# A change to a kernel

A Trainium2 kernel in raw Bass. Each change is traced through the code before it is run; then its result is given, and at the end why.

## The inputs

From the reference program:

~~~python
D_MODEL = 1024
BATCH = 1
SEQ = 256
DEPTH = 1
MEM_LEN = 256
ATT_HEADS = 8
ATT_HEAD_DIM = 64
ATT_WIDTH = ATT_HEADS * ATT_HEAD_DIM
MOBA_BLOCK = 256
MOBA_TOPK = 3
QUERY_CHUNK = 32
REL_BUCKETS = 32
REL_MAX_DIST = 128
CONV_WIDTH = D_MODEL // 2
CONV_K = 3
XATT_HEADS = 4
XATT_HEAD_DIM = 128
XATT_WIDTH = XATT_HEADS * XATT_HEAD_DIM
N_BRANCH = 3
N_EXPERTS = 32
TOP_K = 4
D_EXPERT = D_MODEL
SWIGLU_LIMIT = 7.0
SWIGLU_ALPHA = 1.702
ROUTE_BLOCK = 128
EPS = 1e-5
NEG = -1e30
IN_COLS = 3 * ATT_WIDTH + 3 * CONV_WIDTH + XATT_WIDTH + N_BRANCH * D_MODEL
kernel_name = "hybrid_moba_shortconv_xattn_moe"
_drawn_inputs = setup_inputs
def setup_inputs(seed: int = 0) -> dict:
    key = jax.random.key(seed)
    ks = jax.random.split(key, 24)
    f32 = jnp.float32
    L = DEPTH
    def nrm(k, shape, fan_in):
        return jax.random.normal(k, shape, f32) * (fan_in ** -0.5)
    def gain(k, shape):
        return 1.0 + 0.05 * jax.random.normal(k, shape, f32)
    return {
        "x": jax.random.normal(ks[0], (BATCH, SEQ, D_MODEL), f32),
        "mem": jax.random.normal(ks[1], (BATCH, MEM_LEN, D_MODEL), f32),
        "rel_bias": 0.3 * jax.random.normal(ks[2], (REL_BUCKETS, ATT_HEADS), f32),
        "norm_mix_g": gain(ks[3], (L, D_MODEL)),
        "w_in": nrm(ks[4], (L, D_MODEL, IN_COLS), D_MODEL),
        "b_gate": 0.1 * jax.random.normal(ks[5], (L, N_BRANCH, D_MODEL), f32),
        "conv_w": nrm(ks[6], (L, CONV_K, CONV_WIDTH), CONV_K),
        "norm_mem_g": gain(ks[7], (L, D_MODEL)),
        "w_mem_kv": nrm(ks[8], (L, D_MODEL, 2 * XATT_WIDTH), D_MODEL),
        "w_br_att": nrm(ks[9], (L, ATT_WIDTH, D_MODEL), ATT_WIDTH),
        "w_br_conv": nrm(ks[10], (L, CONV_WIDTH, D_MODEL), CONV_WIDTH),
        "w_br_xatt": nrm(ks[11], (L, XATT_WIDTH, D_MODEL), XATT_WIDTH),
        "w_out": nrm(ks[12], (L, D_MODEL, D_MODEL), D_MODEL),
        "norm_ffn_g": gain(ks[13], (L, D_MODEL)),
        "w_router": nrm(ks[14], (L, D_MODEL, N_EXPERTS), D_MODEL),
        "b_router": 0.01 * jax.random.normal(ks[15], (L, N_EXPERTS), f32),
        "w_gu": nrm(ks[16], (L, N_EXPERTS, D_MODEL, 2 * D_EXPERT), D_MODEL),
        "b_gu": 0.01 * jax.random.normal(ks[17], (L, N_EXPERTS, 2 * D_EXPERT), f32),
        "w_down": nrm(ks[18], (L, N_EXPERTS, D_EXPERT, D_MODEL), D_EXPERT),
        "b_down": 0.01 * jax.random.normal(ks[19], (L, N_EXPERTS, D_MODEL), f32),
        "norm_final_g": gain(ks[20], (D_MODEL,)),
    }
def setup_inputs(seed=0):
    import zlib
    import numpy as np
    out = dict(_drawn_inputs(seed))
    spreads = {}
    factors = {'norm_mem_g': 3.748, 'b_router': 3.136, 'b_gu': 8.0, 'b_down': 8.0}
    for name, (base, spread) in spreads.items():
        noise = np.random.default_rng([zlib.crc32(name.encode()), seed]).standard_normal(out[name].shape)
        drawn = base * np.exp(spread * noise) if base else spread * noise
        out[name] = __import__('jax').numpy.asarray(drawn.astype(out[name].dtype))
    for name, factor in factors.items():
        out[name] = (out[name] * factor).astype(out[name].dtype)
    return out
~~~

## The kernel

This version passes the check below. Parts that the changes do not touch are left out, as marked.

~~~python
import concourse.bass as bass
from concourse import mybir
import numpy as np
import math
from contextlib import ExitStack
P = 128
D = 1024
S = 256
M = 256
ATT_H, ATT_D = 8, 64
X_H, X_D = 4, 128
CONV = 512
E = 32
TOPK = 4
BUCKETS = 32
MAX_DIST = 128
EPS = 1e-5
NEG = -1e30
LIMIT = 7.0
ALPHA = 1.702
F = D
KC = D // P
TT = S // P
SLOTS = 64
PASSES = S // SLOTS
STEPS = PASSES * E
TOEP = 3 * P - 1
RING = 16
PIECE = 2048
DRING = 4
IN_ORDER = 4
QA, KA, VA, CB, CC, CU, QX, GL = 0, 512, 1024, 1536, 2048, 2560, 3072, 3584
PROJ = ([("w_mem_kv", 256 * j) for j in range(4)]
        + [("w_in", col + 256 * j) for col in (QA, KA, VA, CC, CU, QX, CB) for j in range(2)])
BRANCHES = [(1, "w_br_conv"), (0, "w_br_att"), (2, "w_br_xatt")]
GROUPS = [(b, w, half) for b, w in BRANCHES for half in range(2)]
N_PROJ = len(PROJ)
FIRST_HEAD = N_PROJ - ATT_H
N_MIX = N_PROJ + 3 * len(GROUPS) + 4
FIRST_CONV = PROJ.index(("w_in", CU))
HEADS = ATT_H + X_H
MIX_RING = 12
def merged_tile(n):
    return GROUPS[n // 2][2] * 4 + (n % 2) * 2
def mixer_slot(p):
    return (p + 8 - (N_MIX - MIX_RING)) % MIX_RING
def mixer_loads(p):
    return sum(mixer_slot(q) == mixer_slot(p) for q in range(p + 1))
def loads_before(slot):
    return sum(mixer_slot(q) == slot for q in range(N_MIX))
C_ID, C_TRI, C_SLOT, C_HALF, C_PICK = 0, P, 2 * P, 3 * P, 4 * P
C_KEPT = C_PICK + STEPS + 1
def shape_constants():
    c = np.zeros((P, C_KEPT + P), np.float32)
    r = np.arange(P)
    c[:, C_ID:C_ID + P] = np.eye(P)
    c[:, C_TRI:C_TRI + P] = np.triu(np.ones((P, P)), 1)
    c[:, C_SLOT:C_SLOT + P] = np.tile(np.arange(SLOTS), 2)[None]
    c[:, C_HALF:C_HALF + P] = (r[:, None] % (2 * E) // E) == (r[None] // SLOTS)
    c[:, C_PICK:C_KEPT] = (r[:, None] % E) == (np.arange(STEPS + 1)[None] % E)
    c[:, C_KEPT:] = np.eye(P)[::-1]
# ... lines 62 to 73 left out
def trunk_layer(nc, a, out, scratch):
    ctx = ExitStack()
    with ctx:
        build(nc, a, out, scratch, ctx)
def build(nc, a, out, scratch, ctx):
# ... lines 79 to 82 left out
    ALU = mybir.AluOpType
    ACT = mybir.ActivationFunctionType
    AX = mybir.AxisListType
    def sb(name, shape, dt=fp32):
        return nc.alloc_sbuf_tensor(name, shape, dt)
    at_of = {}
    def region(name, shape):
        tensor = sb(name, shape)
        at_of[name] = nc.sbuf_base - 4 * math.prod(shape[1:])
        return tensor
    def rounded(name, shape, where, at):
        return nc.alloc_sbuf_tensor_at(name, shape, fp32r, offset=at_of[where] + 4 * at)
    ring = region("ring", [P, RING, PIECE])
# ... lines 96 to 98 left out
    region_r = region("region_r", [P, 6152])
    scaT = [rounded("scaT0", [P, TT, P], "region_r", 256), rounded("scaT1", [P, TT, P], "region_r", 5000)]
    sel = rounded("sel", [P, P], "region_r", 5256)
    b_parts = rounded("b_parts", [P, 1024], "region_r", 2048)
# ... lines 103 to 105 left out
    mask = nc.alloc_sbuf_tensor_at("mask", [P, TT, E], mybir.dt.bfloat16,
                                   offset=at_of["region_r"] + 4 * 5384)
# ... lines 108 to 110 left out
    norm = sb("norm", [P, 4, 8])
    more_i32 = sb("more_i32", [1, 1], i32)
    best_u = sb("best_u", [P, TT, 8], u32)
    ident = consts[:, C_ID:C_ID + P]
    before = consts[:, C_TRI:C_TRI + P]
    slot_no = consts[:, C_SLOT:C_SLOT + P]
    half_of = consts[:, C_HALF:C_HALF + P]
    pick = consts[:, C_PICK:C_KEPT]
# ... lines 119 to 121 left out
    top, negtop, sums = stats[:, 0], stats[:, 1], stats[:, 2]
# ... lines 123 to 141 left out
    x2 = mem_nat
# ... lines 143 to 151 left out
    bias = region_r[:, 0:2048].rearrange("p (h k) -> p h k", h=ATT_H)
# ... lines 153 to 176 left out
    x2T = region_r[:, 0:2048].rearrange("p (c t) -> p c t", c=KC)
    logit_parts = region_r[:, 4096:4352]
    place = region_r[:, 4096:4096 + 2 * (STEPS + 2)].rearrange("p (t s) -> p t s", t=TT)
    wexp = region_r[:, 4356:4356 + 2 * (STEPS + 1)].rearrange("p (t s) -> p t s", t=TT)
    gat = region_r[:, 0:TT * 2 * SLOTS].rearrange("p (t s) -> p t s", t=TT)
    sca = region_r[:, 4740:4740 + TT * P].rearrange("p (t s) -> p t s", t=TT)
    w_slot = region_r[:, 6132:6133]
    g_pairs = region_r[:, 6140:6148]
    unused = region_r[:, 3584:3584 + TT * P]
    logit = region_r[:, 5316:5380].rearrange("p (t e) -> p t e", t=TT)
    best = region_r[:, 5476:5492].rearrange("p (t k) -> p t k", t=TT)
    best_i = region_r[:, 5492:5508].rearrange("p (t k) -> p t k", t=TT)
    elog = region_r[:, 5876:5940].rearrange("p (t e) -> p t e", t=TT)
    gain_out = ring[:, 8, 0:D]
    rank = region_r[:, 5508:5572].rearrange("p (t e) -> p t e", t=TT)
    small = region_r[:, 5572:5588]
    w_rt = region_r[:, 5588:5844].rearrange("p (c e) -> p c e", c=KC)
    b_rt = region_r[:, 5844:5876]
    wexpT = region_r[0:E, 5876:6132]
    bank = [nc.alloc_psum_tensor(f"bank{n}", [P, 512], fp32) for n in range(8)]
    acc = [bank[0:2], bank[2:4]]
    gate_ps, lin_ps, tr_ps, y_ps = bank[4], bank[5], bank[6], bank[7]
    def sem(name):
        return ctx.enter_context(nc.semaphore(name))
# ... lines 201 to 207 left out
    final_gain_in, out_done, g_pairs_in = sem("final_gain_in"), sem("out_done"), sem("g_pairs_in")
    piece_in = [sem(f"piece_in{n}") for n in range(RING)]
    down_in = [sem(f"down_in{n}") for n in range(DRING)]
    pieces_used, downs_used = sem("pieces_used"), sem("downs_used")
# ... lines 212 to 215 left out
    x2T_done, logit_parts_done, logits_done, rank_done = sem("x2T_done"), sem("logit_parts_done"), sem("logits_done"), sem("rank_done")
    wexpT_done, acc_done = sem("wexpT_done"), sem("acc_done")
    gathered, scaT_done, hidT_done = sem("gathered"), sem("scaT_done"), sem("hidT_done")
# ... lines 219 to 225 left out
    proj_sb, att_scores_read, top_ready = sem("proj_sb"), sem("att_scores_read"), sem("top_ready")
    probs_ready, merged_sb, x2_sb, h2_sb = sem("probs_ready"), sem("merged_sb"), sem("x2_sb"), sem("h2_sb")
    x2T_sb, logit_parts_sb, w_rt_ready, counting_ready = sem("x2T_sb"), sem("logit_parts_sb"), sem("w_rt_ready"), sem("counting_ready")
    best_ready, mask_sb, weights_sb, wexpT_sb = sem("best_ready"), sem("mask_sb"), sem("weights_sb"), sem("wexpT_sb")
    passes_ready = sem("passes_ready")
    gat_ready, sca_ready, sel_ready, xg_sb = sem("gat_ready"), sem("sca_ready"), sem("sel_ready"), sem("xg_sb")
    g_ready, up_read, hid_half, hid_ready = sem("g_ready"), sem("up_read"), sem("hid_half"), sem("hid_ready")
# ... lines 233 to 236 left out
    y_att_sb, gates_sb, router_exp = sem("y_att_sb"), sem("gates_sb"), sem("router_exp")
# ... lines 238 to 240 left out
    def _(sp):
        def mixer_piece(p, src, chunks):
            if p >= MIX_RING:
                sp.wait_ge(pieces_used, p - MIX_RING + 1)
            q = mixer_slot(p)
            sp.dma_start(ring[:, q, :].rearrange("p (c n) -> p c n", c=chunks), src).then_inc(piece_in[q], 16)
# ... lines 247 to 266 left out
        for j in range(4):
            mixer_piece(p, a["w_out"][0, j * 256:(j + 1) * 256, :].rearrange("(c p) n -> p c n", p=P), 2)
            p += 1
        sp.wait_ge(y_att_sb, ATT_H // 2 + X_H)
        sp.dma_start(x_again, a["x"][0].rearrange("(t p) d -> p t d", p=P)).then_inc(x_again_in, 16)
        def up_pair(expert, slot, m):
            sp.dma_start(ring[:, slot:slot + 2, :].rearrange("p k n -> p (k n)"),
                         a["w_gu"][0, bass.ds(expert, 1), m * 256:(m + 1) * 256, :]
                         .rearrange("e (p k) n -> p (e k n)", k=2)).then_inc(piece_in[slot], 16)
        def expert_up(expert, slot0, uses):
            for m in range(KC // 2):
                sp.wait_ge(pieces_used, uses + 2 * m + 1)
                up_pair(expert, slot0 + 2 * m, m)
        def down_piece(expert, j):
            sp.dma_start(dring[:, j, :], a["w_down"][0, bass.ds(expert, 1), j * 256:(j + 1) * 256, :]
                         .rearrange("e (p c) n -> p (e c n)", c=2)).then_inc(down_in[j], 16)
        def expert_down(expert, uses):
            for j in range(DRING):
                sp.wait_ge(downs_used, uses + j)
                down_piece(expert, j)
# ... lines 287 to 302 left out
        down_piece(0, 3)
        sp.wait_ge(passes_ready, 1)
        more = sp.value_load(more_i32[0:1, 0:1], min_val=0, max_val=PASSES - 1)
        with sp.Fori(0, more * (E // 2) + (E // 2 - 1 - IN_ORDER)) as i:
            expert_up((i * 2 + 2) % E, 8, i * 16 + (N_MIX - RING + 17))
            expert_down((i * 2 + 1) % E, i * 8 + 1)
            expert_up((i * 2 + 3) % E, 0, i * 16 + (N_MIX - RING + 25))
# ... lines 310 to 326 left out
    def _(pool):
        pool.wait_ge(dist_sb, 1)
        pool.dma_start(scratch[:, 0:TOEP], bias_of_dist).then_inc(scratch_out, 16)
        pool.wait_ge(scratch_out, 16)
        pool.dma_start(bias, bass.AP(scratch.tensor, 0, [[1, P], [384, ATT_H], [1, 2 * P]])).then_inc(bias_in, 16)
        pool.wait_ge(conv_parts, 2)
        pool.dma_start(b_gu, a["b_gu"]).then_inc(b_gu_in, 16)
        pool.wait_ge(merged_sb, 2 * len(GROUPS))
        pool.dma_start(w_rt, a["w_router"][0].rearrange("(c p) e -> p c e", p=P)).then_inc(router_in, 16)
        pool.dma_start(b_rt, a["b_router"].broadcast_to([P, E])).then_inc(router_in, 16)
        pool.dma_start(g_pairs.rearrange("p (m k) -> p m k", k=2),
                       bass.AP(a["rows"].tensor, 16 * P, [[2, P], [256, 4], [1, 2]])).then_inc(g_pairs_in, 16)
    @block.scalar
    def _(act):
# ... lines 341 to 345 left out
        def square_sums(src, into, n, t):
            act.activation(into[:, t, :], src[:, t, :], ACT.Square, accum_out=norm[:, n, t:t + 1]).then_inc(sq_done, 1)
        def root(n):
            act.wait_ge(mean_done, n + 2)
            act.activation(norm[:, n, 4:6], norm[:, n, 2:4], ACT.Sqrt).then_inc(root_done, 1)
        def w_high_part(p):
            if p >= N_MIX:
                return
            q = mixer_slot(p)
            act.wait_ge(piece_in[q], 16 * mixer_loads(p))
            if p >= 3:
                act.wait_ge(pieces_used, p - 2)
            act.activation(w_high[p % 3][:, :], ring[:, q, :], ACT.Copy).then_inc(w_high_ready, 1)
        def act_high_part(u, src, dst):
            act.wait_ge(gained, u + 1)
            t, half = u % 4 // 2, u % 2
            cut = (slice(None), slice(4 * half, 4 * half + 4), slice(t * P, (t + 1) * P))
            act.activation(dst[cut], src[cut], ACT.Copy).then_inc(act_high, 1)
# ... lines 364 to 399 left out
        def probsT_copy(hh):
            act.wait_ge(probsT_done, hh + 1)
            n = 384 if hh < ATT_H else 512
            act.activation(probsT[hh % 2][:, 0:n], bank[4][:, 0:n], ACT.Copy).then_inc(probsT_sb, 1)
        def pv_high(hh):
            if hh < ATT_H and hh % 2 == 0:
                return
            u, dst = ((hh // 2, y_att_high[:, hh // 2, :]) if hh < ATT_H else
                      (hh - ATT_H // 2, y_x_high[:, hh - ATT_H, :]))
            act.wait_ge(pv_done, u + 1)
            act.activation(dst, bank[5][:, 0:256], ACT.Copy).then_inc(y_att_high_ready, 1)
        def heads(j):
            if 0 <= j - 2 < HEADS:
                probsT_copy(j - 2)
            if 0 <= j - 3 < HEADS:
                pv_high(j - 3)
            if 0 <= j < HEADS:
                exp(j)
# ... lines 418 to 427 left out
        def sigmoid(n):
            b, _, half = GROUPS[n // 2]
            act.wait_ge(pieces_used, N_PROJ + 3 * (n // 2) + n % 2 + 1)
            if n >= 2:
                act.wait_ge(merged_sb, n - 1)
            for k in range(2):
                tile = b * 8 + half * 4 + (n % 2) * 2 + k
                last = act.activation(sig[n % 2][:, k * 256:k * 256 + 256], bank[n % 2][:, k * 256:k * 256 + 256],
                                      ACT.Sigmoid, bias=b_gate[:, tile:tile + 1])
            last.then_inc(gates_sb, 1)
        def merged_high_part(n):
            if n < 8:
                return
            tile = merged_tile(n)
            act.wait_ge(merged_sb, n + 1)
            act.activation(merged_high[:, tile:tile + 2, :], merged[:, tile:tile + 2, :], ACT.Copy)\
                .then_inc(merged_high_ready, 1)
# ... lines 445 to 462 left out
        for t in range(TT):
            act.wait_ge(x2_sb, 2 * t + 2)
            act.wait_ge(sq_done, 2 * TT + t)
            square_sums(x2, squares2, 2, t)
        root(2)
        act.wait_ge(best_ready, 1)
        for t in range(TT):
            last = act.activation(elog[:, t, :], logit[:, t, :], ACT.Exp, bias=small[:, t:t + 1])
        last.then_inc(router_exp, 1)
        for t in range(TT):
            act.activation(h2[:, t, :].rearrange("p (m k q) -> p m k q", m=4, k=2),
                           x2[:, t, :].rearrange("p (m q k) -> p m k q", m=4, k=2),
                           ACT.Copy, scale=norm[:, 2, 6 + t:7 + t]).then_inc(h2_sb, 1)
        act.wait_ge(wexpT_done, 1)
        act.activation(wexpT, bank[7][0:E, 0:TT * P], ACT.Copy).then_inc(wexpT_sb, 1)
        act.wait_ge(passes_ready, 1)
        more = act.value_load(more_i32[0:1, 0:1], min_val=0, max_val=PASSES - 1)
        with act.Fori(0, more * (E // 2) + E // 2) as i:
            for u in range(2):
                s = i * 2 + u
                act.wait_ge(g_ready, s + 1)
                act.activation(sg, g_sb, ACT.Sigmoid, scale=ALPHA).then_inc(sig_ready, 1)
                act.wait_ge(scaT_done, s + 1)
                act.wait_ge(y_ready, s + 1)
# ... lines 487 to 504 left out
    def _(dve):
        steps = [0]
        def link(ins):
            steps[0] += 1
            ins.then_inc(dve_step, 1)
            dve.wait_ge(dve_step, steps[0])
# ... lines 511 to 514 left out
        def rstd(n):
            dve.wait_ge(sq_done, TT * (n + 1))
            dve.tensor_scalar(norm[:, n, 2:4], norm[:, n, 0:2], 1.0 / D, EPS, ALU.mult, ALU.add).then_inc(mean_done, 1)
            dve.wait_ge(root_done, n + 1)
            ins = dve.reciprocal(norm[:, n, 6:8], norm[:, n, 4:6])
            if n == 1:
                ins.then_inc(x_rstd_ready, 1)
            else:
                link(ins)
        def with_gain(ps, gain, dst, half, t, done):
            g4 = gain[:, 4 * half:4 * half + 4].unsqueeze(2).broadcast_to([P, 4, P])
            dve.tensor_tensor(dst[:, 4 * half:4 * half + 4, t * P:(t + 1) * P],
                              ps[:, :].rearrange("p (c t) -> p c t", c=4), g4, ALU.mult).then_inc(done, 1)
        dve.wait_ge(cols_done, 1)
        dve.tensor_copy(cols[:, :], bank[2][:, 0:60]).then_inc(cols_sb, 1)
        def act_low_part(u, src, high, low):
            dve.wait_ge(act_high, u + 1)
            t, half = u % 4 // 2, u % 2
            cut = (slice(None), slice(4 * half, 4 * half + 4), slice(t * P, (t + 1) * P))
            dve.tensor_tensor(low[cut], src[cut], high[cut].bitcast(fp32), ALU.subtract).then_inc(hT_parts, 1)
        def w_low_part(p):
            if p >= N_MIX:
                return
            q = mixer_slot(p)
            dve.wait_ge(w_high_ready, p + 1)
            dve.tensor_tensor(w_low[q][:, :], ring[:, q, :], w_high[p % 3][:, :].bitcast(fp32), ALU.subtract)\
                .then_inc(w_low_ready, 1)
# ... lines 542 to 622 left out
        def head_norm(hh):
            dve.wait_ge(exp_done, hh + 1)
            link(dve.reciprocal(top[:, hh, :], sums[:, hh, :]))
            pr = probs[hh % 2]
            cuts = (slice(0, 256), slice(256, 384 if hh < ATT_H else 512))
            for n, cut in enumerate(cuts):
                last = dve.tensor_scalar(pr[:, cut], pr[:, cut], top[:, hh, n:n + 1], None, ALU.mult)
            last.then_inc(probs_ready, 1)
        def pv_low(hh):
            if hh < ATT_H and hh % 2 == 0:
                return
            u = hh // 2 if hh < ATT_H else hh - ATT_H // 2
            high, low, k = (y_att_high, y_att_low, hh // 2) if hh < ATT_H else (y_x_high, y_x_low, hh - ATT_H)
            dve.wait_ge(y_att_high_ready, u + 1)
            dve.tensor_tensor(low[:, k, :], bank[5][:, 0:256], high[:, k, :].bitcast(fp32), ALU.subtract)\
                .then_inc(y_att_sb, 1)
        def heads_before(j):
            if 0 <= j - 4 < HEADS:
                pv_low(j - 4)
            if 0 <= j - 1 < HEADS:
                head_norm(j - 1)
        def conv_low(k):
            dve.wait_ge(conv_high, k // 2 + 1)
            dve.tensor_tensor(y_conv_low[:, k:k + 2, :], y_conv[:, k:k + 2, :],
                              y_conv_high[:, k:k + 2, :].bitcast(fp32), ALU.subtract).then_inc(conv_parts, 1)
# ... lines 648 to 682 left out
        def merged_low_part(n):
            if n < 8:
                return
            tile = merged_tile(n)
            dve.wait_ge(merged_high_ready, n - 7)
            dve.tensor_tensor(merged_low[:, tile:tile + 2, :], merged[:, tile:tile + 2, :],
                              merged_high[:, tile:tile + 2, :].bitcast(fp32), ALU.subtract).then_inc(merged_parts, 1)
# ... lines 690 to 713 left out
        dve.wait_ge(router_in, 32)
        dve.tensor_tensor(w_rt, w_rt, g_ffn.unsqueeze(2).broadcast_to([P, KC, E]), ALU.mult).then_inc(w_rt_ready, 1)
        dve.wait_ge(consts_in, 16)
        dve.tensor_copy(counting[:, 0, :], before).then_inc(counting_ready, 1)
        link(dve.memset(zero[:, :], 0.0))
        dve.tensor_copy(scaT[1][:, :, :].rearrange("p t s -> p (t s)"), zero[:, 0:1].broadcast_to([P, TT * P])).then_inc(scaT_sb, 1)
        dve.tensor_copy(y_parts[:, :], zero[:, 0:1].broadcast_to([P, 1024])).then_inc(y_ready, 1)
        dve.memset(stats[:, 0, 0:1, :], 0.0).then_inc(hidT_sb, 1)
        dve.memset(stats[:, 1, 0:1, :], 0.0).then_inc(up_read, 1)
        dve.wait_ge(x_again_in, 16)
        for t in range(TT):
            for half in range(2):
# ... lines 726 to 729 left out
                cut = slice(half * 512, half * 512 + 512)
                dve.tensor_tensor(x2[:, t, cut], bank[2 + 2 * t + half][:, :], x_again[:, t, cut], ALU.add).then_inc(x2_sb, 1)
        for u in range(2):
            dve.wait_ge(x2T_done, u + 3)
            dve.tensor_copy(x2T[:, 4 * u:4 * u + 4, P:2 * P], bank[u][:, :].rearrange("p (c t) -> p c t", c=4))\
                .then_inc(x2T_sb, 1)
        for t in range(TT):
            dve.wait_ge(logit_parts_done, t + 1)
            dve.tensor_copy(logit_parts[:, t * P:(t + 1) * P], bank[4 - t][:, 0:P]).then_inc(logit_parts_sb, 1)
        rstd(2)
        dve.wait_ge(logits_done, 1)
        for t in range(TT):
            last = dve.scalar_tensor_tensor(logit[:, t, :], bank[5][:, t * E:(t + 1) * E], norm[:, 2, 6 + t:7 + t], b_rt,
                                            ALU.mult, ALU.add)
        link(last)
        dve.max(best[:, 0, :], logit[:, 0, :])
        link(dve.max(best[:, 1, :], logit[:, 1, :]))
        dve.tensor_scalar(small[:, 0:2], best[:, :, 0], -1.0, None, ALU.mult).then_inc(best_ready, 1)
        dve.max_index(best_u[:, 0, :], best[:, 0, :], logit[:, 0, :])
        link(dve.max_index(best_u[:, 1, :], best[:, 1, :], logit[:, 1, :]))
        link(dve.tensor_copy(best_i, best_u[:, :, :]))
        for k in range(TOPK):
            for t in range(TT):
                if k == 0:
                    last = dve.tensor_scalar(mask[:, t, :], slot_no[:, 0:E], best_i[:, t, 0:1], None, ALU.is_equal)
                else:
                    last = dve.scalar_tensor_tensor(mask[:, t, :], slot_no[:, 0:E], best_i[:, t, k:k + 1],
                                                    mask[:, t, :], ALU.is_equal, ALU.add)
            if k < TOPK - 1:
                link(last)
        last.then_inc(mask_sb, 1)
        dve.wait_ge(rank_done, 1)
        link(dve.scalar_tensor_tensor(rank, bank[4][:, 0:TT * E].rearrange("p (t e) -> p t e", t=TT), 1.0, mask[:, :, :],
                                      ALU.add, ALU.mult))
        link(dve.tensor_scalar(place[:, :, 0:E], rank, -1.0, None, ALU.add))
        def gather_matrices(s):
            for t in range(TT):
                for k in range(2):
                    last = dve.tensor_scalar(gat[:, t, k * SLOTS:(k + 1) * SLOTS], slot_no[:, 0:SLOTS],
                                             place[:, t, bass.ds(s + k, 1)], None, ALU.is_equal)
            last.then_inc(gat_ready, 1)
        def gathered_half(ps, n, half):
            dve.tensor_tensor(xg[n][:, 4 * half:4 * half + 4, :], ps[:, :].rearrange("p (c s) -> p c s", c=4),
                              g_pairs[:, 4 * half:4 * half + 4].unsqueeze(2).broadcast_to([P, 4, 2 * SLOTS]), ALU.mult)\
                .then_inc(xg_sb, 1)
        def scatter_matrix(s):
            for t in range(TT):
                last = dve.tensor_scalar(sca[:, t, :], slot_no, place[:, t, bass.ds(s, 1)], wexp[:, t, bass.ds(s, 1)],
                                         ALU.is_equal, ALU.mult)
            last.then_inc(sca_ready, 1)
        def bias_selector(s):
            dve.tensor_scalar(sel[:, :], half_of, pick[:, bass.ds(s, 1)], None, ALU.mult).then_inc(sel_ready, 1)
        gather_matrices(0)
        for b in range(1, PASSES):
            dve.tensor_scalar(place[:, :, b * E:(b + 1) * E], rank, -1.0 - SLOTS * b, None, ALU.add)
        link(dve.tensor_reduce(small[:, 6:7], bank[4][:, TT * E:(TT + 1) * E], AX.X, ALU.max))
        link(dve.tensor_scalar(small[:, 7:8], small[:, 6:7], float(SLOTS), None, ALU.is_gt))
        for b in range(2, PASSES):
            link(dve.scalar_tensor_tensor(small[:, 6 + b:7 + b], small[:, 6:7], float(SLOTS * b),
                                          small[:, 5 + b:6 + b], ALU.is_gt, ALU.add))
        dve.tensor_copy(more_i32[0:1, 0:1], small[0:1, 5 + PASSES:6 + PASSES]).then_inc(passes_ready, 1)
        dve.wait_ge(router_exp, 1)
        dve.wait_ge(mask_sb, 1)
        link(dve.tensor_tensor(elog, elog, mask[:, :, :], ALU.mult))
        link(dve.tensor_reduce(small[:, 2:4], elog, AX.X, ALU.add))
        link(dve.reciprocal(small[:, 4:6], small[:, 2:4]))
        for t in range(TT):
            for b in range(PASSES):
                last = dve.tensor_scalar(wexp[:, t, b * E:(b + 1) * E], elog[:, t, :], small[:, 4 + t:5 + t], None, ALU.mult)
        dve.memset(wexp[:, :, STEPS:], 0.0)
        last = dve.memset(place[:, :, STEPS:], -1.0)
        last.then_inc(weights_sb, 1)
        bias_selector(0)
        dve.wait_ge(g_pairs_in, 16)
        dve.wait_ge(gathered, 1)
        gathered_half(tr_ps, 0, 0)
        dve.wait_ge(gathered, 2)
        gathered_half(lin_ps, 0, 1)
        dve.wait_ge(weights_sb, 1)
        scatter_matrix(0)
        more = dve.value_load(more_i32[0:1, 0:1], min_val=0, max_val=PASSES - 1)
# ... lines 811 to 852 left out
    def _(pe):
        mm, transpose = pe.matmul, pe.transpose
        def parts(p, chunks):
            pe.wait_ge(w_low_ready, p + 1)
            return [w.rearrange("p (c n) -> p c n", c=chunks) for w in (w_high[p % 3][:, :], w_low[mixer_slot(p)][:, :])]
        def halves_of_first(chunks):
            pe.wait_ge(w_low_half, 1)
            return [w.rearrange("p (c n) -> p c n", c=chunks) for w in (w_high[0][:, :], w_low[mixer_slot(0)][:, :])]
        def product(dst, lhsT, rhs, at_l, at_r, first, last):
            for n, (l, r) in enumerate(((0, 0), (0, 1), (1, 0))):
                ins = mm(dst, lhsT[l][at_l], rhs[r][at_r], start=first and n == 0, stop=last and n == 2)
            return ins
        def transposed(src, u, out_bank, done):
            t, half = u // 2, u % 2
            for c in range(4):
                last = transpose(out_bank[:, c * P:(c + 1) * P], src[:, t, (4 * half + c) * P:(4 * half + c + 1) * P], ident)
            last.then_inc(done, 1)
# ... lines 870 to 913 left out
        def probs_transposed(hh):
            pe.wait_ge(probs_ready, hh + 1)
            if hh:
                pe.wait_ge(probsT_sb, hh)
            pr, dst = probs[hh % 2], bank[4]
            moves = ([(0, 256), (128, 0), (256, 128)] if hh < ATT_H else
                     [(k * 256 + t * P, t * 256 + k * P) for k in range(2) for t in range(TT)])
            for to, at in moves:
                last = transpose(dst[:, to:to + P], pr[:, at:at + P], ident)
            last.then_inc(probsT_done, 1)
# ... lines 924 to 941 left out
        def heads(j):
            if 0 <= j < HEADS:
                scores(j)
            if 0 <= j - 2 < HEADS:
                probs_transposed(j - 2)
            if 0 <= j - 3 < HEADS:
                values(j - 3)
# ... lines 949 to 975 left out
        def gate_logits(n):
            w = parts(N_PROJ + 3 * (n // 2) + n % 2, KC)
            if n < 2:
                pe.wait_ge(proj_sb, N_PROJ - 1 + n)
            else:
                pe.wait_ge(gates_sb, n - 1)
            for k in range(2):
                for c in range(KC):
                    last = product(bank[n % 2][:, k * 256:k * 256 + 256], w, (hT_high, hT_low),
                                   (slice(None), c, slice(k * P, (k + 1) * P)), (slice(None), c, slice(0, S)),
                                   c == 0, c == KC - 1)
            last.then_inc(pieces_used, 1)
# ... lines 988 to 1013 left out
        for j in range(4):
# ... lines 1015 to 1023 left out
                                              (slice(None), k, slice(half * 512, half * 512 + 512)), c == 0, c == KC - 1)
                if j == 3 and n in (1, 3, 5):
                    last.then_inc(mixed_done, 1)
            last.then_inc(pieces_used, 1)
        def scatter(n, t, stop):
            for half in range(2):
                last = mm(acc[t][half][:, :], scaT[n][:, t, :], y_parts[:, half * 512:half * 512 + 512], start=False, stop=stop)
            return last
        pe.wait_ge(merged_sb, 12)
        pe.wait_ge(gates_sb, 12)
        for u in range(4):
            pe.wait_ge(x2_sb, u + 1)
            transposed(x2, u, bank[(6, 7, 0, 1)[u]], x2T_done)
        pe.wait_ge(w_rt_ready, 1)
        for t in range(TT):
            pe.wait_ge(x2T_sb if t else x2T_copied, 2)
            for c in range(KC):
                at = 32 * (c % 4)
                last = mm(bank[4 - t][at:at + 32, 0:P], w_rt[:, c, :], x2T[:, c, t * P:(t + 1) * P],
                          start=(c < 4), stop=(c >= 4))
            last.then_inc(logit_parts_done, 1)
        pe.wait_ge(consts_in, 16)
        for t in range(TT):
            pe.wait_ge(logit_parts_sb, t + 1)
            last = mm(bank[5][:, t * E:(t + 1) * E], logit_parts[:, t * P:(t + 1) * P], pick[:, 0:E], start=True, stop=True)
        last.then_inc(logits_done, 1)
        for t in range(TT):
            for half in range(2):
                mm(acc[t][half][:, :], ident, x2[:, t, half * 512:half * 512 + 512], start=True, stop=False)
        pe.wait_ge(counting_ready, 1)
        pe.wait_ge(mask_sb, 1)
        triangle, ones = counting[:, 0, :], counting[:, 1, :]
        mm(bank[4][:, 0:E], triangle, mask[:, 0, :], start=True, stop=True)
        mm(bank[4][:, E:2 * E], ones, mask[:, 0, :], start=True, stop=False)
        mm(bank[4][:, E:2 * E], triangle, mask[:, 1, :], start=False, stop=True)
        mm(bank[4][:, 2 * E:3 * E], ones, mask[:, 0, :], start=True, stop=False)
        mm(bank[4][:, 2 * E:3 * E], ones, mask[:, 1, :], start=False, stop=True).then_inc(rank_done, 1)
        def gather(ps, half):
            for c in range(4):
                for t in range(TT):
                    at = (4 * half + c) * P
                    last = mm(ps[:, c * P:(c + 1) * P], h2[:, t, at:at + P], gat[:, t, :],
                              start=(t == 0), stop=(t == TT - 1))
            last.then_inc(gathered, 1)
        def bias_rows(k):
            mm((gate_ps, lin_ps)[k][:, :], sel[:, :], b_parts[:, k * 512:k * 512 + 512], start=True, stop=False)
        pe.wait_ge(h2_sb, TT)
        pe.wait_ge(gat_ready, 1)
        gather(tr_ps, 0)
        gather(lin_ps, 1)
        pe.wait_ge(weights_sb, 1)
        for t in range(TT):
            last = transpose(bank[7][0:E, t * P:(t + 1) * P], wexp[:, t, 0:E], ident)
        last.then_inc(wexpT_done, 1)
        pe.wait_ge(wexpT_sb, 1)
        pe.wait_ge(sel_ready, 1)
        pe.wait_ge(xg_sb, 2)
        bias_rows(1)
        more = pe.value_load(more_i32[0:1, 0:1], min_val=0, max_val=PASSES - 1)
        with pe.Fori(0, more * (E // 4) + E // 4) as i:
            for u in range(4):
                s = i * 4 + u
# ... lines 1086 to 1088 left out
                for c in range(KC):
                    if u % 2 == 0 and c % 4 == 0:
                        pe.wait_ge(xg_sb, s + 1 + c // 4)
                    if c % 2 == 0:
                        pe.wait_ge(piece_in[slot0 + c], i * 32 + 16 * (u // 2) + 16 * (loads_before(slot0 + c) + 1))
                    for k, ps in enumerate((gate_ps, lin_ps)):
                        for half in range(2):
                            last = mm(ps[64 * half:64 * half + 64, :], xg[u // 2][:, c, 64 * (u % 2):64 * (u % 2) + 64],
                                      ring[:, slot0 + c, k * F + half * 512:k * F + half * 512 + 512],
                                      start=False, stop=(c == KC - 1))
                    last.then_inc(pieces_used, 1)
                pe.wait_ge(y_ready, s + 1)
                pe.wait_ge(sca_ready, s + 1)
                for t in range(TT):
                    last = transpose(y_ps[:, t * P:(t + 1) * P], sca[:, t, :], ident)
                last.then_inc(scaT_done, 1)
                pe.wait_ge(xg_sb, s + 2)
                if u % 2 == 0:
                    pe.wait_ge(gat_ready, i * 2 + (u // 2 + 2))
                gather(tr_ps, u % 2)
                pe.wait_ge(scaT_sb, s + 1)
                scatter((u + 1) % 2, 0, False)
                pe.wait_ge(hid_ready, s + 1)
# ... lines 1112 to 1140 left out
_INS = ["x", "mem", "rel_bias", "norm_mix_g", "w_in", "b_gate", "conv_w", "norm_mem_g", "w_mem_kv",
        "w_br_att", "w_br_conv", "w_br_xatt", "w_out", "norm_ffn_g", "w_router", "b_router",
        "w_gu", "b_gu", "w_down", "b_down", "norm_final_g"]
def kernel(**inputs):
# ... lines 1145 to 1158 left out
    for name, value in given.items():
        arrays[f"in_{name}_dram"] = value
        args[name] = nc.dram_tensor(f"in_{name}_dram", value.shape, _mybir.dt.from_np(value.dtype), kind="ExternalInput").ap()
    out = nc.dram_tensor("out_0_dram", (1, S, D), _mybir.dt.float32, kind="ExternalOutput").ap()
    scratch = nc.dram_tensor("bias_scratch", [ATT_H, 384], _mybir.dt.float32, kind="Internal").ap()
# ... lines 1164 to 1167 left out
~~~

## The check

Each version is built for the chip and then run in the instruction-level simulator with its race detector on. The run must end, and the outputs must be finite and agree with the reference within bounds. A version can fail by a data race, a semaphore race, a deadlock, NaN or inf, wrong values, a read of memory that it has not written, or a refusal by the build. The simulator fills memory that was never written with NaN and refuses most reads of bytes that still belong to an earlier tile.

## Change 1, to the kernel above

~~~diff
--- before.py
+++ after.py
@@ -55,7 +55,7 @@
     r = np.arange(P)
     c[:, C_ID:C_ID + P] = np.eye(P)
     c[:, C_TRI:C_TRI + P] = np.triu(np.ones((P, P)), 1)
-    c[:, C_SLOT:C_SLOT + P] = np.tile(np.arange(SLOTS), 2)[None]
+    c[:, C_SLOT:C_SLOT + P] = np.tile(np.arange(1, SLOTS + 1), 2)[None]
     c[:, C_HALF:C_HALF + P] = (r[:, None] % (2 * E) // E) == (r[None] // SLOTS)
     c[:, C_PICK:C_KEPT] = (r[:, None] % E) == (np.arange(STEPS + 1)[None] % E)
     c[:, C_KEPT:] = np.eye(P)[::-1]
@@ -185,10 +185,10 @@
     unused = region_r[:, 3584:3584 + TT * P]
     logit = region_r[:, 5316:5380].rearrange("p (t e) -> p t e", t=TT)
     best = region_r[:, 5476:5492].rearrange("p (t k) -> p t k", t=TT)
-    best_i = region_r[:, 5492:5508].rearrange("p (t k) -> p t k", t=TT)
     elog = region_r[:, 5876:5940].rearrange("p (t e) -> p t e", t=TT)
     gain_out = ring[:, 8, 0:D]
-    rank = region_r[:, 5508:5572].rearrange("p (t e) -> p t e", t=TT)
+    expert_no = region_r[:, 5508:5540]
+    chosen = region_r[:, 3072:3328].rearrange("p (t k e) -> p t k e", t=TT, k=TOPK)
     small = region_r[:, 5572:5588]
     w_rt = region_r[:, 5588:5844].rearrange("p (c e) -> p c e", c=KC)
     b_rt = region_r[:, 5844:5876]
@@ -226,6 +226,7 @@
     proj_sb, att_scores_read, top_ready = sem("proj_sb"), sem("att_scores_read"), sem("top_ready")
     probs_ready, merged_sb, x2_sb, h2_sb = sem("probs_ready"), sem("merged_sb"), sem("x2_sb"), sem("h2_sb")
     x2T_sb, logit_parts_sb, w_rt_ready, counting_ready = sem("x2T_sb"), sem("logit_parts_sb"), sem("w_rt_ready"), sem("counting_ready")
+    h2_scale_ready, place_ready = sem("h2_scale_ready"), sem("place_ready")
     best_ready, mask_sb, weights_sb, wexpT_sb = sem("best_ready"), sem("mask_sb"), sem("weights_sb"), sem("wexpT_sb")
     passes_ready = sem("passes_ready")
     gat_ready, sca_ready, sel_ready, xg_sb = sem("gat_ready"), sem("sca_ready"), sem("sel_ready"), sem("xg_sb")
@@ -273,6 +274,9 @@
             sp.dma_start(ring[:, slot:slot + 2, :].rearrange("p k n -> p (k n)"),
                          a["w_gu"][0, bass.ds(expert, 1), m * 256:(m + 1) * 256, :]
                          .rearrange("e (p k) n -> p (e k n)", k=2)).then_inc(piece_in[slot], 16)
+        def up_single(expert, slot, c):
+            sp.dma_start(ring[:, slot, :], a["w_gu"][0, bass.ds(expert, 1), c // 2 * 256:(c // 2 + 1) * 256, :]
+                         .rearrange("e (p k) n -> p (e k n)", k=2)[:, c % 2 * PIECE:(c % 2 + 1) * PIECE]).then_inc(piece_in[slot], 16)
         def expert_up(expert, slot0, uses):
             for m in range(KC // 2):
                 sp.wait_ge(pieces_used, uses + 2 * m + 1)
@@ -303,7 +307,16 @@
         down_piece(0, 3)
         sp.wait_ge(passes_ready, 1)
         more = sp.value_load(more_i32[0:1, 0:1], min_val=0, max_val=PASSES - 1)
-        with sp.Fori(0, more * (E // 2) + (E // 2 - 1 - IN_ORDER)) as i:
+        for c in range(2):
+            sp.wait_ge(pieces_used, N_MIX + c + 1)
+            up_single(2, 8 + c, c)
+        for m in range(1, KC // 2):
+            sp.wait_ge(pieces_used, N_MIX + 2 * m + 2)
+            up_pair(2, 8 + 2 * m, m)
+        expert_down(1, 1)
+        expert_up(3, 0, N_MIX - RING + 25)
+        expert_down(2, 5)
+        with sp.Fori(1, more * (E // 2) + (E // 2 - 1 - IN_ORDER)) as i:
             expert_up((i * 2 + 2) % E, 8, i * 16 + (N_MIX - RING + 17))
             expert_down((i * 2 + 1) % E, i * 8 + 1)
             expert_up((i * 2 + 3) % E, 0, i * 16 + (N_MIX - RING + 25))
@@ -465,16 +478,17 @@
             act.wait_ge(sq_done, 2 * TT + t)
             square_sums(x2, squares2, 2, t)
         root(2)
-        act.wait_ge(best_ready, 1)
-        for t in range(TT):
-            last = act.activation(elog[:, t, :], logit[:, t, :], ACT.Exp, bias=small[:, t:t + 1])
-        last.then_inc(router_exp, 1)
+        act.wait_ge(h2_scale_ready, 1)
         for t in range(TT):
             act.activation(h2[:, t, :].rearrange("p (m k q) -> p m k q", m=4, k=2),
                            x2[:, t, :].rearrange("p (m q k) -> p m k q", m=4, k=2),
                            ACT.Copy, scale=norm[:, 2, 6 + t:7 + t]).then_inc(h2_sb, 1)
+        act.wait_ge(best_ready, 1)
+        for t in range(TT):
+            last = act.activation(elog[:, t, :], logit[:, t, :], ACT.Exp, bias=small[:, t:t + 1])
+        last.then_inc(router_exp, 1)
         act.wait_ge(wexpT_done, 1)
-        act.activation(wexpT, bank[7][0:E, 0:TT * P], ACT.Copy).then_inc(wexpT_sb, 1)
+        act.activation(wexpT, tr_ps[0:E, 0:TT * P], ACT.Copy).then_inc(wexpT_sb, 1)
         act.wait_ge(passes_ready, 1)
         more = act.value_load(more_i32[0:1, 0:1], min_val=0, max_val=PASSES - 1)
         with act.Fori(0, more * (E // 2) + E // 2) as i:
@@ -517,7 +531,10 @@
             dve.tensor_scalar(norm[:, n, 2:4], norm[:, n, 0:2], 1.0 / D, EPS, ALU.mult, ALU.add).then_inc(mean_done, 1)
             dve.wait_ge(root_done, n + 1)
             ins = dve.reciprocal(norm[:, n, 6:8], norm[:, n, 4:6])
-            if n == 1:
+            if n == 2:
+                ins.then_inc(h2_scale_ready, 1)
+                dve.wait_ge(h2_scale_ready, 1)
+            elif n == 1:
                 ins.then_inc(x_rstd_ready, 1)
             else:
                 link(ins)
@@ -715,6 +732,10 @@
         dve.tensor_tensor(w_rt, w_rt, g_ffn.unsqueeze(2).broadcast_to([P, KC, E]), ALU.mult).then_inc(w_rt_ready, 1)
         dve.wait_ge(consts_in, 16)
         dve.tensor_copy(counting[:, 0, :], before).then_inc(counting_ready, 1)
+        def bias_selector(s):
+            dve.tensor_scalar(sel[:, :], half_of, pick[:, bass.ds(s, 1)], None, ALU.mult).then_inc(sel_ready, 1)
+        bias_selector(0)
+        link(dve.tensor_scalar(expert_no, slot_no[:, 0:E], -1.0, None, ALU.add))
         link(dve.memset(zero[:, :], 0.0))
         dve.tensor_copy(scaT[1][:, :, :].rearrange("p t s -> p (t s)"), zero[:, 0:1].broadcast_to([P, TT * P])).then_inc(scaT_sb, 1)
         dve.tensor_copy(y_parts[:, :], zero[:, 0:1].broadcast_to([P, 1024])).then_inc(y_ready, 1)
@@ -735,39 +756,32 @@
                 .then_inc(x2T_sb, 1)
         for t in range(TT):
             dve.wait_ge(logit_parts_done, t + 1)
-            dve.tensor_copy(logit_parts[:, t * P:(t + 1) * P], bank[4 - t][:, 0:P]).then_inc(logit_parts_sb, 1)
+            dve.tensor_copy(logit_parts[:, t * P:(t + 1) * P], bank[6 + t][:, 0:P]).then_inc(logit_parts_sb, 1)
         rstd(2)
         dve.wait_ge(logits_done, 1)
         for t in range(TT):
-            last = dve.scalar_tensor_tensor(logit[:, t, :], bank[5][:, t * E:(t + 1) * E], norm[:, 2, 6 + t:7 + t], b_rt,
+            last = dve.scalar_tensor_tensor(logit[:, t, :], bank[6][:, t * E:(t + 1) * E], norm[:, 2, 6 + t:7 + t], b_rt,
                                             ALU.mult, ALU.add)
         link(last)
         dve.max(best[:, 0, :], logit[:, 0, :])
         link(dve.max(best[:, 1, :], logit[:, 1, :]))
-        dve.tensor_scalar(small[:, 0:2], best[:, :, 0], -1.0, None, ALU.mult).then_inc(best_ready, 1)
         dve.max_index(best_u[:, 0, :], best[:, 0, :], logit[:, 0, :])
         link(dve.max_index(best_u[:, 1, :], best[:, 1, :], logit[:, 1, :]))
-        link(dve.tensor_copy(best_i, best_u[:, :, :]))
-        for k in range(TOPK):
-            for t in range(TT):
-                if k == 0:
-                    last = dve.tensor_scalar(mask[:, t, :], slot_no[:, 0:E], best_i[:, t, 0:1], None, ALU.is_equal)
-                else:
-                    last = dve.scalar_tensor_tensor(mask[:, t, :], slot_no[:, 0:E], best_i[:, t, k:k + 1],
-                                                    mask[:, t, :], ALU.is_equal, ALU.add)
-            if k < TOPK - 1:
-                link(last)
-        last.then_inc(mask_sb, 1)
+        link(dve.tensor_tensor(chosen, expert_no.unsqueeze(1).unsqueeze(1).broadcast_to([P, TT, TOPK, E]),
+                               best_u[:, :, 0:TOPK].unsqueeze(3).broadcast_to([P, TT, TOPK, E]), ALU.is_equal))
+        with nc.allow_low_precision("sums of a few ones"):
+            dve.tensor_reduce(mask[:, :, :], chosen.rearrange("p t k e -> p t e k"), AX.X, ALU.add).then_inc(mask_sb, 1)
+        dve.tensor_scalar(small[:, 0:2], best[:, :, 0], -1.0, None, ALU.mult).then_inc(best_ready, 1)
+        dve.wait_ge(mask_sb, 1)
         dve.wait_ge(rank_done, 1)
-        link(dve.scalar_tensor_tensor(rank, bank[4][:, 0:TT * E].rearrange("p (t e) -> p t e", t=TT), 1.0, mask[:, :, :],
-                                      ALU.add, ALU.mult))
-        link(dve.tensor_scalar(place[:, :, 0:E], rank, -1.0, None, ALU.add))
+        dve.scalar_tensor_tensor(place[:, :, 0:E], bank[7][:, 0:TT * E].rearrange("p (t e) -> p t e", t=TT), 1.0,
+                                 mask[:, :, :], ALU.add, ALU.mult).then_inc(place_ready, 1)
+        dve.wait_ge(place_ready, 1)
         def gather_matrices(s):
-            for t in range(TT):
-                for k in range(2):
-                    last = dve.tensor_scalar(gat[:, t, k * SLOTS:(k + 1) * SLOTS], slot_no[:, 0:SLOTS],
-                                             place[:, t, bass.ds(s + k, 1)], None, ALU.is_equal)
-            last.then_inc(gat_ready, 1)
+            dve.tensor_tensor(gat.rearrange("p t (k s) -> p t k s", k=2),
+                              slot_no[:, 0:SLOTS].unsqueeze(1).unsqueeze(1).broadcast_to([P, TT, 2, SLOTS]),
+                              place[:, :, bass.ds(s, 2)].unsqueeze(3).broadcast_to([P, TT, 2, SLOTS]),
+                              ALU.is_equal).then_inc(gat_ready, 1)
         def gathered_half(ps, n, half):
             dve.tensor_tensor(xg[n][:, 4 * half:4 * half + 4, :], ps[:, :].rearrange("p (c s) -> p c s", c=4),
                               g_pairs[:, 4 * half:4 * half + 4].unsqueeze(2).broadcast_to([P, 4, 2 * SLOTS]), ALU.mult)\
@@ -777,34 +791,31 @@
                 last = dve.tensor_scalar(sca[:, t, :], slot_no, place[:, t, bass.ds(s, 1)], wexp[:, t, bass.ds(s, 1)],
                                          ALU.is_equal, ALU.mult)
             last.then_inc(sca_ready, 1)
-        def bias_selector(s):
-            dve.tensor_scalar(sel[:, :], half_of, pick[:, bass.ds(s, 1)], None, ALU.mult).then_inc(sel_ready, 1)
         gather_matrices(0)
-        for b in range(1, PASSES):
-            dve.tensor_scalar(place[:, :, b * E:(b + 1) * E], rank, -1.0 - SLOTS * b, None, ALU.add)
-        link(dve.tensor_reduce(small[:, 6:7], bank[4][:, TT * E:(TT + 1) * E], AX.X, ALU.max))
+        link(dve.tensor_reduce(small[:, 6:7], bank[7][:, TT * E:(TT + 1) * E], AX.X, ALU.max))
         link(dve.tensor_scalar(small[:, 7:8], small[:, 6:7], float(SLOTS), None, ALU.is_gt))
         for b in range(2, PASSES):
             link(dve.scalar_tensor_tensor(small[:, 6 + b:7 + b], small[:, 6:7], float(SLOTS * b),
                                           small[:, 5 + b:6 + b], ALU.is_gt, ALU.add))
         dve.tensor_copy(more_i32[0:1, 0:1], small[0:1, 5 + PASSES:6 + PASSES]).then_inc(passes_ready, 1)
+        for b in range(1, PASSES):
+            dve.tensor_scalar(place[:, :, b * E:(b + 1) * E], place[:, :, 0:E], float(-SLOTS * b), None, ALU.add)
+        dve.wait_ge(g_pairs_in, 16)
+        dve.wait_ge(gathered, 1)
+        gathered_half(tr_ps, 0, 0)
         dve.wait_ge(router_exp, 1)
         dve.wait_ge(mask_sb, 1)
         link(dve.tensor_tensor(elog, elog, mask[:, :, :], ALU.mult))
         link(dve.tensor_reduce(small[:, 2:4], elog, AX.X, ALU.add))
         link(dve.reciprocal(small[:, 4:6], small[:, 2:4]))
         for t in range(TT):
-            for b in range(PASSES):
-                last = dve.tensor_scalar(wexp[:, t, b * E:(b + 1) * E], elog[:, t, :], small[:, 4 + t:5 + t], None, ALU.mult)
+            dve.tensor_scalar(wexp[:, t, 0:STEPS].rearrange("p (b e) -> p b e", b=PASSES),
+                              elog[:, t, :].unsqueeze(1).broadcast_to([P, PASSES, E]), small[:, 4 + t:5 + t], None, ALU.mult)
         dve.memset(wexp[:, :, STEPS:], 0.0)
         last = dve.memset(place[:, :, STEPS:], -1.0)
         last.then_inc(weights_sb, 1)
-        bias_selector(0)
-        dve.wait_ge(g_pairs_in, 16)
-        dve.wait_ge(gathered, 1)
-        gathered_half(tr_ps, 0, 0)
         dve.wait_ge(gathered, 2)
-        gathered_half(lin_ps, 0, 1)
+        gathered_half(y_ps, 0, 1)
         dve.wait_ge(weights_sb, 1)
         scatter_matrix(0)
         more = dve.value_load(more_i32[0:1, 0:1], min_val=0, max_val=PASSES - 1)
@@ -1024,40 +1035,50 @@
                                               (slice(None), k, slice(half * 512, half * 512 + 512)), c == 0, c == KC - 1)
                 if j == 3 and n in (1, 3, 5):
                     last.then_inc(mixed_done, 1)
+                if j == 3 and n == 5:
+                    pe.wait_ge(merged_sb, 12)
+                    for u in range(2):
+                        pe.wait_ge(x2_sb, u + 1)
+                        transposed(x2, u, bank[6 + u], x2T_done)
             last.then_inc(pieces_used, 1)
         def scatter(n, t, stop):
             for half in range(2):
                 last = mm(acc[t][half][:, :], scaT[n][:, t, :], y_parts[:, half * 512:half * 512 + 512], start=False, stop=stop)
             return last
-        pe.wait_ge(merged_sb, 12)
-        pe.wait_ge(gates_sb, 12)
-        for u in range(4):
-            pe.wait_ge(x2_sb, u + 1)
-            transposed(x2, u, bank[(6, 7, 0, 1)[u]], x2T_done)
-        pe.wait_ge(w_rt_ready, 1)
-        for t in range(TT):
+        def logit_parts_of(t):
             pe.wait_ge(x2T_sb if t else x2T_copied, 2)
             for c in range(KC):
                 at = 32 * (c % 4)
-                last = mm(bank[4 - t][at:at + 32, 0:P], w_rt[:, c, :], x2T[:, c, t * P:(t + 1) * P],
+                last = mm(bank[6 + t][at:at + 32, 0:P], w_rt[:, c, :], x2T[:, c, t * P:(t + 1) * P],
                           start=(c < 4), stop=(c >= 4))
             last.then_inc(logit_parts_done, 1)
+        pe.wait_ge(w_rt_ready, 1)
+        logit_parts_of(0)
+        pe.wait_ge(gates_sb, 12)
+        for u in range(2, 4):
+            pe.wait_ge(x2_sb, u + 1)
+            transposed(x2, u, bank[u - 2], x2T_done)
+        logit_parts_of(1)
         pe.wait_ge(consts_in, 16)
         for t in range(TT):
             pe.wait_ge(logit_parts_sb, t + 1)
-            last = mm(bank[5][:, t * E:(t + 1) * E], logit_parts[:, t * P:(t + 1) * P], pick[:, 0:E], start=True, stop=True)
+            last = mm(bank[6][:, t * E:(t + 1) * E], logit_parts[:, t * P:(t + 1) * P], pick[:, 0:E], start=True, stop=True)
         last.then_inc(logits_done, 1)
+        def bias_rows(k):
+            mm((gate_ps, lin_ps)[k][:, :], sel[:, :], b_parts[:, k * 512:k * 512 + 512], start=True, stop=False)
         for t in range(TT):
             for half in range(2):
                 mm(acc[t][half][:, :], ident, x2[:, t, half * 512:half * 512 + 512], start=True, stop=False)
+        pe.wait_ge(sel_ready, 1)
+        bias_rows(1)
         pe.wait_ge(counting_ready, 1)
         pe.wait_ge(mask_sb, 1)
         triangle, ones = counting[:, 0, :], counting[:, 1, :]
-        mm(bank[4][:, 0:E], triangle, mask[:, 0, :], start=True, stop=True)
-        mm(bank[4][:, E:2 * E], ones, mask[:, 0, :], start=True, stop=False)
-        mm(bank[4][:, E:2 * E], triangle, mask[:, 1, :], start=False, stop=True)
-        mm(bank[4][:, 2 * E:3 * E], ones, mask[:, 0, :], start=True, stop=False)
-        mm(bank[4][:, 2 * E:3 * E], ones, mask[:, 1, :], start=False, stop=True).then_inc(rank_done, 1)
+        mm(bank[7][:, 0:E], triangle, mask[:, 0, :], start=True, stop=True)
+        mm(bank[7][:, E:2 * E], ones, mask[:, 0, :], start=True, stop=False)
+        mm(bank[7][:, E:2 * E], triangle, mask[:, 1, :], start=False, stop=True)
+        mm(bank[7][:, 2 * E:3 * E], ones, mask[:, 0, :], start=True, stop=False)
+        mm(bank[7][:, 2 * E:3 * E], ones, mask[:, 1, :], start=False, stop=True).then_inc(rank_done, 1)
         def gather(ps, half):
             for c in range(4):
                 for t in range(TT):
@@ -1065,21 +1086,17 @@
                     last = mm(ps[:, c * P:(c + 1) * P], h2[:, t, at:at + P], gat[:, t, :],
                               start=(t == 0), stop=(t == TT - 1))
             last.then_inc(gathered, 1)
-        def bias_rows(k):
-            mm((gate_ps, lin_ps)[k][:, :], sel[:, :], b_parts[:, k * 512:k * 512 + 512], start=True, stop=False)
         pe.wait_ge(h2_sb, TT)
         pe.wait_ge(gat_ready, 1)
         gather(tr_ps, 0)
-        gather(lin_ps, 1)
+        pe.wait_ge(passes_ready, 1)
+        gather(y_ps, 1)
+        more = pe.value_load(more_i32[0:1, 0:1], min_val=0, max_val=PASSES - 1)
+        pe.wait_ge(xg_sb, 1)
         pe.wait_ge(weights_sb, 1)
         for t in range(TT):
-            last = transpose(bank[7][0:E, t * P:(t + 1) * P], wexp[:, t, 0:E], ident)
+            last = transpose(tr_ps[0:E, t * P:(t + 1) * P], wexp[:, t, 0:E], ident)
         last.then_inc(wexpT_done, 1)
-        pe.wait_ge(wexpT_sb, 1)
-        pe.wait_ge(sel_ready, 1)
-        pe.wait_ge(xg_sb, 2)
-        bias_rows(1)
-        more = pe.value_load(more_i32[0:1, 0:1], min_val=0, max_val=PASSES - 1)
         with pe.Fori(0, more * (E // 4) + E // 4) as i:
             for u in range(4):
                 s = i * 4 + u
@@ -1089,6 +1106,8 @@
                 for c in range(KC):
                     if u % 2 == 0 and c % 4 == 0:
                         pe.wait_ge(xg_sb, s + 1 + c // 4)
+                    if u == 2 and c == 1:
+                        pe.wait_ge(piece_in[slot0 + c], 16 * (loads_before(slot0 + c) + 1))
                     if c % 2 == 0:
                         pe.wait_ge(piece_in[slot0 + c], i * 32 + 16 * (u // 2) + 16 * (loads_before(slot0 + c) + 1))
                     for k, ps in enumerate((gate_ps, lin_ps)):
@@ -1105,6 +1124,8 @@
                 pe.wait_ge(xg_sb, s + 2)
                 if u % 2 == 0:
                     pe.wait_ge(gat_ready, i * 2 + (u // 2 + 2))
+                if u == 0:
+                    pe.wait_ge(wexpT_sb, 1)
                 gather(tr_ps, u % 2)
                 pe.wait_ge(scaT_sb, s + 1)
                 scatter((u + 1) % 2, 0, False)
~~~

### Trace

1. The diff, in its order.
- `C_SLOT` constants become 1..64, twice.
- `best_i` and `rank` go; `expert_no` is region_r 5508:5540 and `chosen` is 3072:3328.
- Semaphores `h2_scale_ready` and `place_ready` are new.
- SP: `up_single`, a peeled first trip, `Fori(1, ...)`.
- ACT: h2 copies move ahead of the exps; wexpT is read from `tr_ps` (bank 6).
- `rstd(2)` increments `h2_scale_ready`.
- DVE: `bias_selector(0)` moves up beside `counting`, where `expert_no` is now computed; logit parts come from banks 6 and 7, logits from bank 6, ranks from bank 7; the mask is built by compare and reduce; `place` is 1-based; `gather_matrices` is one op; `gathered_half(y_ps, 0, 1)`.
- PE: x2 transposes 0 and 1 move into the w_out loop; logit parts are split; `bias_rows(1)` moves ahead of the rank matmuls; gather 1 goes to y_ps; wexp transposes go to tr_ps; a wait on slot0+1 and a `wexpT_sb` wait are added.

2. Slot numbering. `expert_no` = slot_no[:, 0:32] - 1 = 0..31, matching max_index values. `place` = (count before + 1) * mask, so a chosen token holds 1.. and an unchosen one holds 0. For pass b it holds place - 64b: count 64 gives 65, then 1 in pass 1, matching slot number 1. Unchosen gives 0, -64, -128, -192, never in 1..64. Columns 128 and 129 get -1. The numbering agrees in gather and scatter.

3. SP's peeled trip. N_MIX = 18 + 18 + 4 = 40. The old i = 0 `expert_up(2, 8, 41)` waited for 42, 44, 46, 48. The new code waits for 41 and 42 for the singles, then 2m+42 = 44, 46, 48 for the pairs. `expert_down(1, 1)`, `expert_up(3, 0, 49)` and `expert_down(2, 5)` follow; i = 1 then has `expert_up(4, 8, 57)`. The counts continue. Slot 9 now has its own increment, and PE asks for 16 * (loads_before(9) + 1) at u = 2, c = 1. On later trips the same threshold stays met; the c = 0 wait, at i*32 + 16 + ..., covers the pair loaded there. The initial loads are left out, but expert 0's pair at slot 8 increments only piece_in[8] if it uses `up_pair`. No deadlock shows here.

4. ACT order. `h2_scale_ready` comes from the reciprocal into norm[:, 2, 6:8], and ACT waits for 1 before using it as scale; DVE also waits for it before using the value. The exps then wait for `best_ready`, now incremented after the mask is reduced. DVE reaches it without any wait on ACT beyond `root_done`. No circle there.

5. Banks 6 and 7 on PE. Transposes u = 0, 1 write them after `merged_sb` 12; `x2T_copied` 2 precedes `logit_parts_of(0)` into bank 6. `logit_parts_of(1)` writes bank 7 after the same evacuation. The logit matmuls write bank 6 only after `logit_parts_sb` 1, so bank 6's parts have been copied. Rank matmuls write bank 7 after mask_sb, which follows the copy of bank 7. Gather 0 writes bank 6 after `gat_ready`, later than the logit read on DVE. Gather 1 writes y_ps = bank 7 after `passes_ready`; the reduce of bank 7 is linked ahead of that increment. The bank moves are ordered.

6. `bias_rows(1)` and bank 5. Bank 5 holds the fourth w_out output; DVE reads it for x2_sb 4. PE waits for x2_sb 4 at u = 3 of the later transposes, ahead of `bias_rows(1)`. The old bank 5 use for logits is gone. The destination is free.

7. The operands of `bias_rows(1)`: is `sel` intact when PE reads it? `sel = rounded("sel", [P, P], "region_r", 5256)` places 128 four-byte words at 5256..5383. `logit = region_r[:, 5316:5380]` is unchanged, and lies wholly inside, at sel columns 60..123. `mask` starts at 5384, so it is clear of both. Formerly `bias_selector(0)` ran after `router_exp` and `weights_sb`, once logit was dead. Now it runs before logit is written.

8. The DVE sequence is: `bias_selector(0)` (sel_ready = 1), zeroing, x2, x2T, logit parts, `rstd(2)`, `dve.wait_ge(logits_done, 1)`, then `scalar_tensor_tensor(logit[:, t, :], ...)` for t = 0 (words 5316..5347) and t = 1 (5348..5379). The PE sequence is: logit matmuls, `last.then_inc(logits_done, 1)`, four `ident` matmuls, `pe.wait_ge(sel_ready, 1)`, `bias_rows(1)` reading all of `sel`.

9. Does anything order these? PE's wait is on `sel_ready`, met long before. The next PE wait tied to logit, `mask_sb`, stands after `bias_rows(1)`. DVE's wait is on `logits_done`, incremented by the matmul before `bias_rows(1)`; no later PE increment is awaited before the logit write. So the write of 5316..5379 and the read of 5256..5383 run with no semaphore between them in either direction. The Trainium skill's overview says that engines run in parallel and synchronize only through semaphores. The moved block lost `wexpT_sb` and `xg_sb` 2 ahead of `bias_rows(1)`; those formerly kept it far after logit.

10. Consequence for values: even if PE reads sel early, the first use of `bias_rows(0)` comes after; its call is left out, so which sel it reads is not printed. Whatever the order, sel columns 60..123 carry logits until the next selector write. This is secondary to the unordered pair.

11. Remaining places. `chosen` at 3072:3328 abuts b_parts (2048..3071) and is below `unused` (3584); other users of region_r are left out. The compare takes best_u as uint32 against fp32; VectorE converts integers to fp32 and 0..31 is exact. Reducing into bf16 mask is under `allow_low_precision`, with sums of 0 or 1. `place` 4096..4355 is written over logit_parts after `rank_done`, which follows PE's reads of them. `expert_no` 5508..5539 ends before `small` at 5572. The wexp transposes into bank 6 follow `xg_sb` 1, and the loop's gather into bank 6 waits for `wexpT_sb`. DVE's wait for `gathered` 2 is met through `passes_ready`, incremented earlier in DVE's order. No deadlock appears.

12. Weighing: the one firm fault is sel and logit sharing words 5316..5379 while live together, written by DVE and read by PE without a wait. It lies on every schedule and is met before the expert loop, ahead of any comparison of outputs. Damaged biases would come second. The forecast is a data race reported between the logit write and the `sel` operand of `bias_rows(1)`.

Verdict before the run: it fails with a data race (chance of passing: 4 in 100).

### Result

The version read memory that it had not written, or went out of bounds.

~~~text
RuntimeError: Attempt to read data for sbuf tensor sel_51 (id: 13) accessed memory that's potentially conflicting with
  - region_r (line 87, 
~~~

## Trying a fix

Step 7 found it. The message, cut after "line 87,", refuses a read of `sel` because of `region_r`: `logit` 5316..5379 lies inside `sel` 5256..5383. Moving `logit` onto `w_rt`, dead by `logits_done`, keeps `bias_rows(1)` early.

~~~diff
--- before.py
+++ after.py
@@ -184,5 +184,5 @@
     g_pairs = region_r[:, 6140:6148]
     unused = region_r[:, 3584:3584 + TT * P]
-    logit = region_r[:, 5316:5380].rearrange("p (t e) -> p t e", t=TT)
+    logit = region_r[:, 5588:5652].rearrange("p (t e) -> p t e", t=TT)
     best = region_r[:, 5476:5492].rearrange("p (t k) -> p t k", t=TT)
     elog = region_r[:, 5876:5940].rearrange("p (t e) -> p t e", t=TT)
~~~

The 64 words 5588..5651 leave `sel` intact. Of the printed views they lie in `w_rt` only, and DVE writes them after both `logit_parts_done` waits and `logits_done`, when PE has read `w_rt`. `b_rt` starts at 5844 and `small` ends at 5587. The risks are a left-out later user of those words, or a left-out write into `sel` or `chosen` between their new early writes and their reads. A pass is likely. Chance of passing: 82 in 100.

The patched version passed the check.

The pass confirms that `logit` at 5588..5651 leaves `sel` intact and meets no conflict with `w_rt` in the simulator; it was not run on a chip. The patch cures the fault, adds no wait and gives up no part of the change. Which instruction read `sel` remains inferred. Moving `bias_selector(0)` alone back behind `dve.wait_ge(router_exp, 1)` would deadlock: DVE would wait for `rank_done` before it increments `sel_ready`, and PE would wait for `sel_ready` before the rank matmuls. `bias_rows(1)` would have to move back behind those matmuls too, which undoes part of the change.

## Why change 1 failed

The rule that decides the case is printed in the check: most reads of bytes that still belong to an earlier tile are refused. Likely the refused read is the one in `bias_rows(1)`, after the logit write had taken the shared words.

Before the change the same words were shared in turn. DVE passed `dve.wait_ge(router_exp, 1)`, after ACT's last logit read, before it wrote `sel`.

A chip could be harmed too (not run). The Trainium skill's overview says that unsynchronized engines run in parallel, and a late matmul would multiply `b_parts` by logits instead of selector values.

The trace in hindsight. Steps 7 to 9 reached the right bytes and instructions. Step 12 chose the wrong class: "The forecast is a data race". It gave no weight to the check on whose bytes are read. Step 7 had already found two names over the same 64 words. If the short DVE write lands during the four `ident` matmuls, the refusal comes at the read.

Step 4 is wrong that DVE reaches `best_ready` "without any wait on ACT beyond `root_done`". `rstd(2)` also waits for `sq_done`, which ACT increments. ACT does so before it waits for `h2_scale_ready` or `best_ready`, so there is still no circle.

The damaged biases of step 10 come from the same overlap, which the patched version lacks.

To carry over. When a write to a tensor placed over a shared region moves earlier, intersect its word range with every view written between the new place and its last read, and with every view whose earlier values are still to be read at the new place. If an overlap has two tensor names, weigh the refused read before the race report.
